# A change to a kernel

A Trainium2 kernel in raw Bass. Each change is traced through the code before it is run; then its result is given, and at the end why.

## The inputs

From the reference program:

~~~python
D_MODEL = 2048
BATCH = 1
SEQ = 256
DEPTH = 1
DILATED_GROUPS = ((128, 1), (512, 4), (2048, 16))
N_ATTN_GROUPS = len(DILATED_GROUPS)
HEADS_PER_GROUP = 4
HEAD_DIM = 128
N_ATTN_HEADS = N_ATTN_GROUPS * HEADS_PER_GROUP
QKV_W = N_ATTN_HEADS * HEAD_DIM
ATTN_OUT = HEADS_PER_GROUP * HEAD_DIM
REL_BUCKETS = 32
REL_MAX_DIST = 2048
D_INNER = 2 * D_MODEL
SSM_HEAD_DIM = 64
SSM_HEADS = D_INNER // SSM_HEAD_DIM
SSM_GROUPS = 8
HEADS_PER_SSM_GROUP = SSM_HEADS // SSM_GROUPS
D_STATE = 128
CONV_K = 4
CHUNK = 128
CONV_DIM = D_INNER + 2 * SSM_GROUPS * D_STATE
D_FF = ((8 * D_MODEL // 3 + 255) // 256) * 256
SPLITS = (QKV_W, QKV_W, QKV_W, D_INNER, CONV_DIM, SSM_HEADS, D_MODEL, D_MODEL)
N_IN = sum(SPLITS)
EPS = 1e-6
BRANCH_WIDTH = D_MODEL // 2
N_BRANCH = 3
PLE_DIM = 256
NORM_EPS = 1e-6
LRU_BLOCK = 64
LRU_BLOCKS = BRANCH_WIDTH // LRU_BLOCK
CONV_WIDTH = 4
LRU_C = 8.0
NSA_HEADS = BRANCH_WIDTH // HEAD_DIM
NSA_KV_HEADS = 2
CMP_BLOCK = 32
CMP_STRIDE = 16
def setup_inputs(seed=0):
    out = dict(first_inputs(seed))
    for name, value in second_inputs(seed + 1).items():
        if name != "x":
            out[name + "_2"] = value
    return out
def setup_inputs(seed=0):
    import zlib
    import numpy as np
    out = dict(_drawn_inputs(seed))
    spreads = {}
    factors = {'b_mod': 3.621,
     'conv_b': 8.0,
     'd_skip': 4.404,
     'ssm_norm_w': 3.161,
     'conv_b_2': 2.744,
     'lru_ba_2': 52.161,
     'lru_bx_2': 22.084,
     'cmp_pos_2': 8.0,
     'nsa_q_gain_2': 8.0,
     'nsa_k_gain_2': 8.0,
     'fox_q_gain_2': 8.0,
     'fox_k_gain_2': 8.0}
    for name, (base, spread) in spreads.items():
        noise = np.random.default_rng([zlib.crc32(name.encode()), seed]).standard_normal(out[name].shape)
        drawn = base * np.exp(spread * noise) if base else spread * noise
        out[name] = jnp.asarray(drawn.astype(out[name].dtype))
    for name, factor in factors.items():
        out[name] = (out[name] * factor).astype(out[name].dtype)
    return out
~~~

## The kernel

This version passes the check below. Parts that the changes do not touch are left out, as marked.

~~~python
from contextlib import ExitStack
import numpy as np
import concourse.bass as bass
from concourse import mybir
F32 = mybir.dt.float32
F32R = mybir.dt.float32r
ALU = mybir.AluOpType
ACT = mybir.ActivationFunctionType
AX = mybir.AxisListType
P = 128
S = 256
D = 2048
DT = D // P
# ... lines 14 to 19 left out
PHASES = [
    ("ple", 2, 8), ("qs", 12, 12), ("qkv", 24, 24), ("dt", 1, 1), ("gs", 16, 16),
    ("ssm0", 40, 40), ("sp0", 16, 16), ("ssm1", 40, 40), ("sp1", 16, 16),
    ("ap", 4, 8), ("ga", 16, 16), ("wo", 16, 16),
    ("fi", 88, 88), ("fo", 64, 16),
    ("lx", 8, 8), ("lg", 8, 8), ("bf", 1, 1), ("nq", 20, 20), ("cmp", 8, 2), ("bra", 24, 32),
    ("ng", 8, 8), ("fx", 24, 24), ("brb", 24, 32), ("fg", 8, 8), ("brc", 24, 32),
    ("w2", 16, 16), ("pg", 16, 16),
]
C0, E0 = {}, {}
_c = _e = 0
for _n, _k, _r in PHASES:
    C0[_n], E0[_n] = _c, _e
    _c, _e = _c + _k, _e + _r
CHUNKS = _c
KFO = 11
NFO = 64
CST = [
    ("c", 16), ("bmod", 96), ("n1", 16), ("n2", 16), ("fin", 16), ("cw", 48 * 4), ("cb", 48),
    ("dtb", 1), ("alog", 1), ("dsk", 32), ("ssmn", 32), ("rel", 12),
    ("b2", 125), ("cw2", 32), ("cb2", 8), ("ba", 8), ("bx", 8), ("lam", 8), ("pos", 64),
# ... lines 41 to 55 left out
def first_and_second_block(nc, w16, w11, wm, cst_d, onehot, xt, pt, wab, cw2, out):
    ctx = ExitStack()
    with ctx:
# ... lines 59 to 61 left out
        def sb(name, shape, offset, dt=F32):
            return nc.alloc_sbuf_tensor_at(name, shape, dt, offset=offset)
# ... lines 64 to 87 left out
        def C(name, a=0, n=1):
            return cst[:, CO[name] + a:CO[name] + a + n]
        def Cd(name, a):
            return cst[:, CO[name] + a:CO[name] + a + 1]
        ident = C("ident", 0, 128)
# ... lines 93 to 108 left out
        qkv = sb("qkv", [P, 36, S], W)
# ... lines 110 to 156 left out
        x2T = sb("x2T", [P, DT, S], W + 49152)
# ... lines 158 to 163 left out
        tm2 = sb("tm2", [P, 4, S], W + 98304)
# ... lines 165 to 178 left out
        nk = sb("nk", [P, 20, S], R2)
# ... lines 180 to 193 left out
        fx = sb("fx", [P, 24, S], R2)
# ... lines 195 to 205 left out
        x1f_d = nc.dram_tensor("x1f_d", [P, DT * S], F32, kind="Internal").ap()
# ... lines 207 to 216 left out
        shaped = sem("shaped")
# ... lines 218 to 234 left out
        acts_ok = sem("acts_ok")
# ... lines 236 to 254 left out
        x1_st, x2_in = sem("x1_st"), sem("x2_in")
# ... lines 256 to 264 left out
        yb_ok = sem("yb_ok")
        zf_ok, gn_mm, gn_ok = sem("zf_ok"), sem("gn_mm"), sem("gn_ok")
        kp_ok, cw2_in, kc_mm, kc_ev = sem("kp_ok"), sem("cw2_in"), sem("kc_mm"), sem("kc_ev")
        hq, hm, hv, hr = sem("head_squares"), sem("head_sum"), sem("head_recip"), sem("head_root")
        hn_ok = sem("head_normed")
        ln_ok = sem("logs_taken")
        hct_mm, hct_ev = sem("hidden_turned"), sem("hidden_moved")
        tm_free = sem("tm_free")
# ... lines 273 to 279 stand in the diff
        YB = (3, 4, 0, 1)
        XT = (1, 5, 3, 4)
        B2, _b = {}, 0
        for name, n in (("lx", 8), ("lg", 8), ("mga", 16), ("bf", 1), ("nq", 20), ("ng", 8), ("mgb", 16),
                        ("fx", 24), ("fg", 8), ("mgc", 16)):
            B2[name] = _b
            _b += n
        NSA_N = [0, 2, 4, 6, 12, 16]
        BATCH = [(kind, 4 * g, q) for g in range(2) for q in (1, 0) for kind in range(3)]
        BATCH += [(3, 4 * g, q) for g in range(2) for q in (1, 0)]
        NSA_B = 12
        RIDES = {b: [2 * b + 2, 2 * b + 3] for b in range(10)} | {10: [22], 11: [23]}
        RIDES |= {NSA_B + b: [4 * b + n for n in range(4)] for b in range(4)}
# ... lines 293 to 306 stand in the diff
                    REGION.append((2 + i, 0))
                elif triple:
                    REGION.append(((e + 1) % 2 if t == 0 else E0[name] % 2, 1 if t == 2 else 0))
# ... lines 310 to 316 stand in the diff
        def acc_of(e):
            bank, half = REGION[e]
            if bank >= 2:
                return pw[:, bank - 2, :]
            return accp[:, bank, :] if WIDE[e] else accp[:, bank, half * S:half * S + S]
        def out_of(n):
            by_dve, count = FREED[n - 1]
            return (summed if by_dve else evac), count
# ... lines 325 to 328 left out
        for n0, c0, k, per in ((8, C0["qkv"] + 2, 16, 1.4), (12, C0["sp0"] + 4, 12, 1), (15, C0["sp1"] + 4, 12, 1), (18, C0["ga"] + 2, 4, 3),
                               (19, C0["wo"] + 2, 4, 2), (20, C0["fi"] + 10, 16, 4)):
            for i in range(k):
                MPIECE.setdefault(c0 + int(i * per), []).append(int(4 * n0) + i)
        MWAIT = {C0["sp0"] + 3: (grp, 5), C0["sp1"] + 3: (grp, 9), C0["fi"] + 3: (used, 2 * C0["fi"])}
# ... lines 334 to 338 left out
        for m in range(32):
            on_dve = m >= 8 and m % 4 < 2
            _d += on_dve
            MBY.append((on_dve, _d, m + 1 - _d))
# ... lines 343 to 356 left out
        def _(sp):
            sp.dma_start(cst[:, :], cst_d).then_inc(cst_in, 16)
            def piece(m):
# ... lines 360 to 363 left out
                if 6 <= m < 32:
                    on_dve, by_dve, by_pe = MBY[m - 6]
                    sp.wait_ge(mod_used_d if on_dve else mod_used, by_dve if on_dve else by_pe)
                b = MORDER[m // 4]
                sp.dma_start(mod_slot(m), wm[one(b), m % 4].rearrange("a p k n -> p (a k) n")).then_inc(mod_landed(m)[0], 16)
            def load(c):
# ... lines 370 to 376 left out
                elif C0["fo"] <= c < C0["lx"]:
                    n = c - C0["fo"]
                    sp.dma_start(raw[:, c % 4, 0:KFO, :], w11[n:n + 1].rearrange("a p k n -> p (a k) n")).then_inc(raw_in[c % 4], 16)
                else:
                    n = c if c < C0["fo"] else c - NFO
# ... lines 382 to 393 left out
            for c in range(C0["qkv"], CHUNKS):
# ... lines 395 to 399 left out
            for n in range(4):
# ... lines 401 to 403 left out
                sp.dma_start(out[:, n * 4 * S:(n + 1) * 4 * S],
                             x2T[:, 4 * n:4 * n + 4, :].rearrange("p k n -> p (k n)")).then_inc(out_st, 16)
# ... lines 406 to 408 left out
        def _(pe):
            def chunk(c, e, rhs, nk=16, start=True, stop=True, after=None):
                if start:
                    pe.wait_ge(*out_of(after or e - 1))
                pe.wait_ge(lo_done, c + 1)
                for k in range(nk):
                    x2 = rhs(k)
                    wh, wl = whi[:, c % 4, k, :], wlo[:, c % 4, k, :]
                    first, last = start and k == 0, stop and k == nk - 1
                    mm = product(acc_of(e), wh, wl, x2, first, last, WIDE[e])
                    if k == 7 or k == nk - 1:
# ... lines 420 to 449 left out
            def leads(c, e, ready, hi, lo, n, rms, quarters_of=None):
                for i in range(4):
                    acc = acc_of(e + i)
                    pe.wait_ge(lo_done, c + i + 1)
                    for k in range(16):
# ... lines 455 to 464 left out
                        elif quarters_of == i and k in (3, 11):
                            mm.then_inc(lead_q, 1)
            def triple(c, e, n, after):
                pe.wait_ge(*out_of(after))
# ... lines 469 to 500 left out
            def halves(c, e, rhs, kts, ms=1, hs=range(2), last=1):
                pe.wait_ge(lo_done, c + 1)
                for h in hs:
                    n = 8 // kts // ms
                    for r in range(n):
                        eh = e + (h * n + r)
                        if eh >= 2:
                            pe.wait_ge(*out_of(eh - 1))
# ... lines 509 to 530 left out
            for q in range(4):
# ... lines 532 to 541 left out
                if q == 0:
                    pe.wait_ge(*out_of(8))
# ... lines 544 to 551 left out
            for c in range(C0["qkv"], C0["gs"]):
                e = E0["qkv"] + c - C0["qkv"]
                chunk(c, e, acts, after={E0["qkv"]: E0["qs"] + 6, E0["qkv"] + 1: E0["qs"] + 8}.get(e))
                if c in MSUM:
                    mod_block(MSUM[c])
            pe.wait_ge(*out_of(E0["qs"] + 12))
            pe.wait_ge(oneh_in, 16)
            pe.wait_ge(mod_ok, 12)
            for g in range(3):
                mm = pe.matmul(pw[0:4, g, :], C("rel", 4 * g, 4)[0:33, :], oneh[0:33, g, :], start=True, stop=True)
# ... lines 562 to 565 left out
            for n in range(6):
                if n >= 2:
                    pe.wait_ge(tp_ev, n - 1)
                for m in range(2):
                    for t in range(2):
                        mm = pe.transpose(pw[:, 4 + n % 2, (2 * m + t) * P:(2 * m + t + 1) * P],
                                          qkv[:, 24 + 2 * n + m, t * P:(t + 1) * P], ident)
                mm.then_inc(tp_mm, 1)
            def logits(u):
                j, q = UNITS[u]
                nk = P * (q + 1)
# ... lines 577 to 581 left out
                for g in range(3):
                    mm = pe.matmul(flat[:, g * S:g * S + nk], qkv[:, 4 * g + j, q * P:(q + 1) * P],
# ... lines 584 to 677 left out
            def opened(h):
                c0, e0 = C0[f"sp{h}"], E0[f"sp{h}"]
                for i in range(3):
                    if i < 2:
                        pe.wait_ge(*out_of(e0 + i - 1))
# ... lines 683 to 713 left out
            for c in range(4):
                pe.wait_ge(lo_done, C0["ap"] + c + 1)
                for h in range(2):
                    e = E0["ap"] + 2 * c + h
                    pe.wait_ge(*out_of(e - 1))
# ... lines 719 to 727 left out
            eight("wo", merged, late(merged, 15, acts_ok, 2))
            leads(C0["fi"], E0["fi"], 0, lambda k: uh2[k // 8][:, k % 8, :], lambda k: ul2[k // 8][:, k % 8, :], SW,
                  lambda: rms_summed(2, S))
            triple(C0["fi"] + 4, E0["fi"] + 4, 1, E0["fi"])
            for c in range(C0["fi"] + 7, C0["fo"]):
                chunk(c, E0["fi"] + c - C0["fi"], acts, after=E0["fi"] + 5 if c == C0["fi"] + 7 else None)
                if c in MSUM:
                    mod_block(MSUM[c])
            def down(i):
                for m in range(2):
                    for q in range(4):
                        rhs = lambda k, q=q: hid2[:, KFO * q + k]
                        if i == 0 and m == 0 and q == 3:
                            rhs = late(rhs, KFO - 1, acts_ok, 4)
                        chunk(C0["fo"] + 4 * m + q + 8 * i, E0["fo"] + m + 2 * i, rhs,
                              nk=KFO, start=q == 0, stop=q == 3)
# ... lines 744 to 752 left out
            def branch_chunk(ph, n):
                c, e = C0["br" + ph] + n, E0["br" + ph] + n // 3 * 4 + n % 3
# ... lines 755 to 757 left out
                def rhs(k):
                    if n == 2 and ph == "a" and k == 0:
                        pe.wait_ge(acts_ok, 7)
                    if n == 2 and ph == "b" and k == 0:
                        pe.wait_ge(yb_ok, 8)
                    if n == 2 and ph == "c":
                        pe.wait_ge(yb_ok, 8 + k + 1)
# ... lines 765 to 768 left out
            triple(C0["lx"] + 4, E0["lx"] + 4, 2, E0["lx"])
# ... lines 770 to 808 left out
            for j in range(8):
# ... lines 810 to 812 left out
                if j % 4 == 0:
                    pe.wait_ge(*out_of(e - 1))
# ... lines 815 to 822 left out
            pe.wait_ge(*out_of(E0["cmp"] + 2))
# ... lines 824 to 836 left out
            transposes([nk[:, n, :] for n in (14, 15, 18, 19)], 6)
            head_sum(6, 30)
            branch_chunk("a", 1)
            def att_logits(b):
# ... lines 841 to 847 left out
                for r in range(4):
# ... lines 849 to 851 left out
                    qq = (fx if kind == 3 else nk)[:, h, q * P:(q + 1) * P]
                    kk = (kcT[:, 15 * kv:15 * kv + 15], nk[:, 12 + kv, 0:n], nk[:, 16 + kv, 0:n], fx[:, 8 + h, 0:n])[kind]
# ... lines 854 to 868 left out
            def att_values(b):
# ... lines 870 to 875 left out
                for r in range(4):
                    o = pw[:, 4, r * P:(r + 1) * P]
                    ts = range(q + 1 if kind else 1)
                    for t in ts:
                        if kind == 0:
                            l, x = vcn[0:15, kv, :], pT2[0:15, b % 2, 2 * r, :]
                        elif kind == 3:
# ... lines 883 to 902 left out
            for c in range(8):
                chunk(C0["ng"] + c, E0["ng"] + c, acts)
            for c in range(25):
                if c < 24:
                    chunk(C0["fx"] + c, E0["fx"] + c, acts)
                if c == 1:
                    pe.wait_ge(zf_ok, 2)
                    pe.wait_ge(aF, 8 + sum(x < NSA_B for x in CLOSED))
                    for t in range(2):
                        mm = pe.transpose(pw[:, 4, t * P:(t + 1) * P], zf[:, t * P:(t + 1) * P], ident)
                    mm.then_inc(gn_mm, 1)
# ... lines 914 to 920 stand in the diff
                branch_chunk("b", n)
            for c in range(8):
                chunk(C0["fg"] + c, E0["fg"] + c, acts)
            for n in range(24):
# ... lines 925 to 927 left out
            sixteen("w2", merged2, late(merged2, 15, acts_ok, 8), {8: lambda: rms_summed(4, S, sqF[:, 0, :])})
            pe.wait_ge(h_ok, 1)
            sixteen("pg", acts, late(acts, 15, h_ok, 2))
        @block.scalar
        def _(act):
            def hi(c):
# ... lines 934 to 938 left out
                k = KFO if C0["fo"] <= c < C0["lx"] else 16
# ... lines 940 to 942 left out
            def take(c, e, out, func=ACT.Copy, n=S, rows=P, **kw):
                act.wait_ge(used, 2 * (c + SHARED[e]) + 2)
                bank, half = REGION[e]
                act.activation(out, accp[0:rows, bank, half * S:half * S + n], func, **kw).then_inc(evac, 1)
# ... lines 947 to 950 left out
            def inverse_root(o, v, t, scale=1.0, bias=None):
                kw = {} if bias is None else {"bias": bias}
# ... lines 953 to 963 left out
            act.activation(cact[:, :], C("c", 0, 16), ACT.Silu).then_inc(cact_ok, 1)
            act.wait_ge(x_in, 16)
            act.activation(sqX[:, 8:16, :], xT[:, 8:16, :], ACT.Square).then_inc(e_sq, 1)
            for n in range(2):
                act.activation(nudge[:, n:n + 1], C("c", n, 1), ACT.Copy).then_inc(silu_d, 1)
            act.activation(nudge[:, 2:3], C("c"), ACT.Copy).then_inc(s0_ev, 1)
# ... lines 970 to 989 left out
            for q in range(4):
# ... lines 991 to 995 left out
                if q == 0:
                    embed_take(1, 1)
                    act.wait_ge(*out_of(8))
# ... lines 999 to 1002 left out
            hi(C0["qkv"])
            for g in range(3):
                act.wait_ge(used, 2 * (C0["qs"] + 9 + g) + 2)
                for i in range(4 * g, 4 * g + 4):
                    act.activation(qkv[:, i, :], QACC[i], ACT.Copy).then_inc(evac, 1)
                if g == 0:
                    hi(C0["qkv"] + 1)
            for c in range(C0["qkv"], C0["dt"]):
# ... lines 1011 to 1017 left out
            act.activation(aneg[0:64, :], C("alog")[0:64, :], ACT.Exp).then_inc(spe, 1)
# ... lines 1019 to 1024 left out
            def gs_take(c):
# ... lines 1026 to 1028 left out
                take(C0["gs"] + c, E0["gs"] + c, gsb[:, c % 8, :], ACT.Sigmoid)
                if c % 4 == 3:
                    n = c // 4
                    act.wait_ge(*out_of(E0["gs"] + c + 1))
# ... lines 1033 to 1045 left out
            def bias(u):
                j, q = UNITS[u]
                nk = P * (q + 1)
                src = bass.AP(tensor=bw_d.tensor, offset=bw_d.offset + j * P * 1536 + 255 - P * q,
                              ap=[[1535, P], [512, 3], [1, nk]])
                act.dma_start(biasT[:, u % 2, :, 0:nk], src).then_inc(bias_in[u % 2], 16)
            gs_take(1)
            act.wait_ge(brow_st, 80)
            bias(0)
# ... lines 1055 to 1058 left out
            for u in range(8):
                if u + 1 < 8:
                    if u:
                        act.wait_ge(aA, u)
                    bias(u + 1)
                j, q = UNITS[u]
                act.wait_ge(aA, u + 1)
                act.activation(lgt[:, u % 2, 0:3, 0:P * (q + 1)], lgt[:, u % 2, 0:3, 0:P * (q + 1)], ACT.Exp,
                               bias=nmx[:, u % 2, 0:1], accum_out=sums[:, u % 2, 0:1]).then_inc(aX, 1)
# ... lines 1068 to 1078 left out
            def group(i, h, gg):
# ... lines 1080 to 1084 left out
                for j in range(10):
# ... lines 1086 to 1088 left out
                    if 1 <= j <= 6:
                        act.wait_ge(conv_d, 6 * g + 2 + j)
                        o = bct[:, gg, j - 1, :] if j <= 2 else xs[:, gg, j - 3, :]
                        act.activation(o, cv[:, (j - 1) % 2, :], ACT.Silu).then_inc(silu_d, 1)
                    if j == 2:
# ... lines 1094 to 1096 left out
                        for r in range(8):
                            for t in range(2):
                                act.activation(dec[:, r, t, :], acb[:, r, t, :], ACT.Relu, scale=-1.0, bias=acn[:, t, one(g * 8 + r)])
# ... lines 1100 to 1108 left out
                    if j < 6:
                        act.wait_ge(conv_d, 6 * g + 1 + j)
                        take(c, e, ub[:, j % 2, 3:259])
# ... lines 1112 to 1114 left out
                    else:
                        if j == 6:
                            act.wait_ge(grp, g + 1)
                        take(c, e, sz[:, j - 6, :], ACT.Silu)
# ... lines 1119 to 1125 left out
            def shape(e, buf, func, **kw):
                act.wait_ge(*out_of(e + 1))
                act.activation(buf, buf, func, **kw).then_inc(shaped, 1)
# ... lines 1129 to 1156 left out
            for i in range(4):
# ... lines 1158 to 1160 left out
                for j in range(4 * i, 4 * i + 4):
# ... lines 1162 to 1164 left out
                    take(C0["ga"] + j, E0["ga"] + j, tm[:, j % 4, :], ACT.Sigmoid)
# ... lines 1166 to 1168 left out
            def unnormed(j):
                act.wait_ge(*out_of(E0["wo"] + j + 1))
                act.activation(sqw[:, j % 2, :], x1[:, j, :], ACT.Square)
                act.activation(uh2[j // 8][:, j % 8, 0:S], x1[:, j, :], ACT.Copy, scale=gain2[:, one(j)]).then_inc(u_hi, 1)
            for j in range(16):
                split_hi(C0["wo"] + j + 1)
                if j:
                    unnormed(j - 1)
            hi(C0["fi"] + 2)
# ... lines 1178 to 1181 left out
            hi(C0["fi"] + 3)
            log_root(2, rstd[:, :], xq[:, 1, :], xq[:, 0, :])
            for n in range(4, 8):
                hi(C0["fi"] + n)
                hi_quarter(n, nx)
            for j in range(2 * FF_T):
                if j >= 6:
                    split_hi(C0["fi"] + j + 1)
                if j % 2 == 0:
                    if j < 4:
                        shape(E0["fi"] + j, tf[:, j, :], ACT.Silu, bias=spl[:, 1 + j:2 + j])
                    else:
                        shape(E0["fi"] + j, tf[:, j % 4, :], ACT.Silu)
# ... lines 1195 to 1199 left out
            def out_tile(n):
                act.wait_ge(*out_of(E0["fo"] + n + 1))
                act.activation(act_hi[:, n, :], xr[:, n % 4, :], ACT.Copy, scale=lcon[:, n // 8, n % 8:n % 8 + 1]).then_inc(u_hi, 1)
                act.dma_start(x1f_d[:, wide(n, S)], xr[:, n % 4, :]).then_inc(x1f_st, 16)
# ... lines 1204 to 1207 left out
            for n in range(16):
                if n < 14:
                    x1_tile(n + 2)
                for q in range(4):
                    split_hi(C0["fo"] + 4 * n + q + 1)
# ... lines 1213 to 1223 left out
                if n == 8:
                    hi(C0["lx"] + 6)
            hi(C0["lx"] + 7)
            def branch_take(ph, n):
# ... lines 1228 to 1249 stand in the diff
                if j >= 6:
                    hi(C0["lg"] + j - 6)
                act.wait_ge(post, j - 2)
                take(C0["lx"] + j, E0["lx"] + j, ub2[:, j % 4, 3:259], ACT.Identity, bias=Cd("b2", B2["lx"] + j))
                if j == 6:
                    log_root(4, root3[:, :], stat[:, 0, :], stat[:, 3, :])
            for j in range(8):
# ... lines 1257 to 1269 left out
                take(c, e, gl[:, j, :], ACT.Silu, bias=C("b2", B2["lg"] + j))
                if j % 4 == 1:
# ... lines 1272 to 1274 left out
                    for t in range(4):
                        act.activation(lr[:, t, :], pw[:, t, 0:S], ACT.Sigmoid, bias=C("ba", 4 * i + t))
                        ins = act.activation(li[:, t, :], pw[:, t, S:2 * S], ACT.Sigmoid, bias=C("bx", 4 * i + t))
# ... lines 1278 to 1282 left out
            take(c, e, zf[:, :], ACT.Identity, bias=C("b2", B2["bf"]))
            hi(C0["nq"] + 1)
            act.wait_ge(*out_of(E0["bf"] + 1))
            act.activation(zf[0:24, :], zf[0:24, :], ACT.Sigmoid).then_inc(zf_ok, 1)
# ... lines 1287 to 1290 left out
            def head_root(n, o, v, t, cols):
# ... lines 1292 to 1295 left out
                act.activation(v, pw[:, 5, 0:cols], ACT.Identity, scale=1.0 / P, bias=spl[:, 7:8]).then_inc(hv, 1)
# ... lines 1297 to 1299 left out
            for c in range(20):
# ... lines 1301 to 1303 left out
                if c - 2 in NSA_N:
                    if c == 2:
                        act.wait_ge(lru_y, 2)
                    act.wait_ge(*out_of(E0["nq"] + c))
                    head_squares(NSA_N.index(c - 2), two(nk, c - 2))
                take(C0["nq"] + c, E0["nq"] + c, nk[:, c, :], ACT.Identity, bias=C("b2", B2["nq"] + c))
            act.dma_start(cw2s[:, :, :, :], cw2).then_inc(cw2_in, 16)
            for j in range(8):
                split_hi(C0["cmp"] + j + 1)
                if j % 4 == 3:
                    c, e = C0["cmp"] + j, E0["cmp"] + j // 4
                    take(c, e, hct[0:30, j // 4, :], ACT.Silu, n=256, rows=30)
# ... lines 1316 to 1330 left out
            def attention(b0, b1, ph):
                for b in range(b0, b1):
# ... lines 1333 to 1336 left out
                    for r in range(4):
                        kw = {"accum_out": sums[:, b % 2, r:r + 1]} if kind else {}
                        ins = act.activation(l[:, r, 0:n], l[:, r, 0:n], ACT.Exp, bias=nmx[:, b % 2, r:r + 1], **kw)
# ... lines 1340 to 1349 left out
                                   ACT.Copy).then_inc(aC, 1)
            attention(0, NSA_B, "a")
            for t in range(8):
                gate_take("ng", t)
                if t == 2:
# ... lines 1355 to 1373 stand in the diff
                branch_take("b", n)
            for t in range(8):
                gate_take("fg", t)
            act.wait_ge(yb_ok, 16)
            act.wait_ge(x1f_st, 256)
            act.dma_start(x2T[:, :, :].rearrange("p k n -> p (k n)"), x1f_d).then_inc(x2_in, 16)
            for n in range(24):
                branch_take("c", n)
            act.wait_ge(acts_ok, 8)
            act.dma_start(eT[:, :, :].rearrange("p k n -> p (k n)"), e_d).then_inc(e_in, 16)
            for j in range(16):
                split_hi(C0["w2"] + j + 1)
                if j == 3:
                    act.wait_ge(e_in, 16)
                    act.activation(sqF[:, :, :], eT[:, :, :], ACT.Square).then_inc(e_sq, 1)
                if j == 10:
                    root(5, rstd[:, :], sqF[:, 0, :])
            for j in range(16):
                split_hi(C0["pg"] + j + 1)
                shape(E0["pg"] + j, tm2[:, j % 4, :], ACT.Sigmoid)
        @block.vector
        def _(dve):
            def lo(c):
# ... lines 1397 to 1399 left out
                k = KFO if C0["fo"] <= c < C0["lx"] else 16
# ... lines 1401 to 1404 left out
            def add(c, e, out):
                dve.wait_ge(used, 2 * c + 2)
                dve.tensor_reduce(out, acc_of(e).rearrange("p (a n) -> p n a", a=2), AX.X, ALU.add).then_inc(summed, 1)
# ... lines 1408 to 1473 left out
            def mod_finish(n):
                dve.wait_ge(mod_mm, n + 1)
                b = MORDER[n]
                dve.tensor_tensor(modT[:, 4 * b:4 * b + 4], pw[:, 5, 0:4], C("bmod", 4 * b, 4), ALU.add).then_inc(mod_ok, 1)
# ... lines 1478 to 1545 left out
            for q in range(4):
# ... lines 1547 to 1550 left out
                modulate(q, xT, gain1, C("n1", 0, 16), 0, 16)
                low_quarter(q, xT)
                if q == 3:
                    dve.drain().then_inc(acts_ok, 1)
# ... lines 1555 to 1560 left out
            lo(C0["qkv"])
            lo(C0["qkv"] + 1)
            for c in range(C0["qkv"], C0["dt"]):
                split_lo(c + 1)
                ride(c)
                e = E0["qkv"] + c - C0["qkv"]
                add(c, e, qkv[:, 12 + c - C0["qkv"], :])
# ... lines 1568 to 1571 left out
            dve.tensor_scalar(dtr[:, :], dtr[:, :], C("dtb")[0:64, :], None, ALU.add)
            dve.drain()
            dve.wait_ge(*out_of(E0["gs"]))
# ... lines 1575 to 1586 left out
            def biased(u):
                j, q = UNITS[u]
                nk = P * (q + 1)
# ... lines 1590 to 1595 left out
                flat = pw[:, 0:2, :].rearrange("p b n -> p (b n)")[:, 0:768].rearrange("p (g n) -> p g n", g=3)[:, :, 0:nk]
                l = lgt[:, u % 2, 0:3, 0:nk]
                dve.scalar_tensor_tensor(l, flat, ATT_SCALE, biasT[:, u % 2, :, 0:nk], ALU.mult, ALU.add)
# ... lines 1599 to 1647 left out
            def group(i, h, gg):
# ... lines 1649 to 1652 left out
                def convolve(j):
                    dve.wait_ge(*out_of((E0[ph] + 10 * gg + j + 20 * i) + 1))
# ... lines 1655 to 1704 left out
                dve.wait_ge(*out_of((E0[ph] + 10 * gg + 9 + 20 * i) + 1))
# ... lines 1706 to 1738 left out
            dve.tensor_scalar(lcon[:, 0, :], C("lam", 0, 8), -1.0, None, ALU.mult)
# ... lines 1740 to 1746 left out
            def gate_a(m):
                dve.wait_ge(*out_of(E0["ga"] + m + 1))
# ... lines 1749 to 1765 left out
            dve.drain().then_inc(acts_ok, 1)
            def scale_shift(h, t):
                dve.scalar_tensor_tensor(gain2[:, t], modT[:, 64 + t.start:64 + t.stop], 1.0, C("n2", t.start, t.stop - t.start), ALU.add, ALU.mult)
# ... lines 1769 to 1783 left out
            for j in range(16):
                c, e = C0["wo"] + j, E0["wo"] + j
# ... lines 1786 to 1800 left out
            lo(C0["fi"] + 2)
# ... lines 1802 to 1804 left out
            lo(C0["fi"] + 3)
# ... lines 1806 to 1822 left out
            lo(C0["fi"] + 4)
            low_fi(0)
            normed_fi(1)
            lo(C0["fi"] + 5)
            low_fi(1)
            lo(C0["fi"] + 6)
# ... lines 1829 to 1831 left out
            lo(C0["fi"] + 7)
            low_fi(3)
            for j in range(4):
                a = acc_of(E0["fi"] + j)
                dve.wait_ge(used, 2 * (C0["fi"] + j) + 2)
                dve.tensor_tensor(tf[:, j, :], a[:, 0:S], rstd[:, :], ALU.mult)
                dve.tensor_reduce(spl[:, 1 + j:2 + j], a[:, S:S + 2], AX.X, ALU.add).then_inc(summed, 1)
            dve.drain().then_inc(acts_ok, 1)
            def hidden(f):
                dve.wait_ge(shaped, SH0["fi"] + f + 1)
# ... lines 1842 to 1851 left out
            for j in range(2 * FF_T):
                c, e = C0["fi"] + j, E0["fi"] + j
# ... lines 1854 to 1860 left out
                elif j >= 4:
# ... lines 1862 to 1868 left out
            dve.drain().then_inc(acts_ok, 1)
            dve.memset(ssum[:, :, :], 0.0)
            dve.tensor_tensor(lcon[:, 0:2, :].rearrange("p a k -> p (a k)"), C("fin", 0, 16), C("ln2", 0, 16), ALU.mult)
# ... lines 1872 to 1877 left out
            for n in range(16):
                for q in range(4):
                    c = C0["fo"] + 4 * n + q
# ... lines 1881 to 1885 left out
                add_scaled(c, E0["fo"] + n, xr[:, n % 4, :], modT[:, 80 + n:81 + n])
# ... lines 1887 to 1908 left out
            def lead_out(j):
# ... lines 1910 to 1913 left out
                dve.tensor_scalar(u, u, Cd("b2", B2["lx"] + j), None, ALU.add)
# ... lines 1915 to 1938 left out
            for _ in range(2):
                dve.drain().then_inc(acts_ok, 1)
# ... lines 1941 to 1951 left out
            for j in range(8):
                if j >= 3:
                    lo(C0["lg"] + j - 3 if j < 6 else C0["lg"] + 3) if j < 7 else None
                if j >= 4:
                    dve.wait_ge(*out_of(E0["lx"] + j + 1))
# ... lines 1957 to 1960 left out
            for i in range(2):
# ... lines 1962 to 1980 left out
                for t in range(4):
                    g = gl[:, 4 * i + t, :]
                    dve.wait_ge(*out_of(E0["lg"] + 4 * i + t + 1))
                    dve.tensor_tensor(g, g, lt[:, t, :], ALU.mult)
                    dve.drain()
                    ins = pair(yb_hi[:, 4 * i + t, :], yb_lo[:, 4 * i + t, :], g)
                ins.then_inc(lru_y, 1)
                if i == 0:
                    lo(C0["lg"] + 8)
# ... lines 1990 to 2001 stand in the diff
                            dve.drain()
                            dve.tensor_tensor(o if ph == "c" else accM[:, m, :], o, accM[:, m, :], ALU.add)
                        if ph == "c":
                            dve.drain()
                            ins = pair(m2_hi[:, m, :], m2_lo[:, m, :], o)
# ... lines 2007 to 2011 left out
            dve.tensor_scalar(C("gnq"), C("gnq"), ATT_SCALE, None, ALU.mult)
            dve.tensor_scalar(C("gfq"), C("gfq"), ATT_SCALE, None, ALU.mult)
# ... lines 2014 to 2019 left out
            def block_tokens():
                for x in range(2):
                    for v in range(2):
                        src = nk[:, 8 + 2 * x + v, :].rearrange("p (c t) -> p t c", t=16)
                        for r in range(2):
                            dve.tensor_tensor(kp[:, x, 16 * r:16 * r + 16, 15 * v:15 * v + 15], src[:, :, r:r + 15],
                                              C("pos", 32 * x + 16 * r, 16).rearrange("p (t a) -> p t a", a=1).to_broadcast([P, 16, 15]),
# ... lines 2027 to 2030 left out
            for c in range(2, 20):
                split_lo(C0["nq"] + c + 1)
                if c - 3 in NSA_N:
                    n = NSA_N.index(c - 3)
                    head_norm(n, two(nk, c - 3), C("gnq") if n < 4 else C("gnk"))
# ... lines 2036 to 2038 left out
                if c == 12:
                    dve.wait_ge(*out_of(E0["nq"] + 12))
# ... lines 2041 to 2053 left out
            dve.scalar_tensor_tensor(kcT[:, :], kcT[:, :], C("gnk"), kcs[:, 1, :], ALU.mult, ALU.mult)
            dve.drain().then_inc(hn_ok, 1)
            def att_bias(b):
# ... lines 2057 to 2063 left out
                mask = (C("tri", 0, 256) if q else C("tri", 128, 128)) if kind else C("cmask", 15 * q, 15)
# ... lines 2065 to 2073 left out
            def att_scale(b):
# ... lines 2075 to 2079 left out
                if kind == 0:
                    dve.tensor_tensor(l, l, C("cmask", 30 + 15 * q, 15).rearrange("p (a n) -> p a n", a=1).to_broadcast([P, 4, 15]), ALU.mult)
# ... lines 2082 to 2094 left out
            def att_moved(b):
                kind, h0, q = BATCH[b]
                if kind < 2:
                    return
                dve.wait_ge(aO, 8 + b + 1)
# ... lines 2100 to 2106 stand in the diff
                pair(yb_hi[:, t, :], yb_lo[:, t, :], src[:, t, :]).then_inc(yb_ok, 1)
            def attention(b0, b1, ph):
                att_bias(b0)
                for b in range(b0, b1):
                    if b + 1 < b1:
# ... lines 2112 to 2121 left out
            for t in range(8):
                if t != 3:
                    split_lo(C0["ng"] + t + 1)
# ... lines 2125 to 2128 left out
                gated("ng", nk, t)
                if t == 2:
                    split_lo(C0["ng"] + t + 2)
                    softplus(zf[f, :], [sft[f, k, :] for k in (0, 1, 2, 3)], sft[f, 4, :], 4, cut=False)
                    dve.tensor_scalar(sft[f, 4, :], sft[f, 4, :], -1.0, None, ALU.mult)
                    dve.memset(sft[f, 0, :], 1.0)
                    dve.drain()
                    dve.tensor_tensor_scan(zf[f, :], sft[f, 0, :], sft[f, 4, :], 0.0, ALU.mult, ALU.add)
# ... lines 2137 to 2142 stand in the diff
                if 3 <= c < 19 and c % 2:
                    n = (c - 3) // 2
                    head_norm(7 + n, two(fx, 2 * n), C("gfq") if n < 4 else C("gfk"))
            attention(NSA_B, len(BATCH), "b")
            for n in range(16, 24):
                branch_post("b", n)
            for t in range(8):
                split_lo(C0["fg"] + t + 1)
# ... lines 2151 to 2156 stand in the diff
                    for k in range(n // 3 * 2, n // 3 * 2 + 2):
                        dve.scalar_tensor_tensor(x2T[:, k, :], x2T[:, k, :], C("fin", k), root3[:, :], ALU.mult, ALU.mult)
            dve.drain().then_inc(acts_ok, 1)
            for j in range(16):
                c, e = C0["w2"] + j, E0["w2"] + j
# ... lines 2162 to 2172 left out
                add_onto(c, e, x2T[:, j, :])
                dve.drain()
                ins = pair(act_hi[:, j, :], act_lo[:, j, :], x2T[:, j, :])
                if j >= 14:
                    ins.then_inc(h_ok, 1)
            def finish(m):
                o = t3[:, m % 2, :]
                dve.scalar_tensor_tensor(o, eT[:, m, :], C("pleg", m), rstd[:, :], ALU.mult, ALU.mult)
                dve.wait_ge(shaped, SH0["pg"] + m + 1)
                dve.drain()
                dve.tensor_tensor(o, o, tm2[:, m % 4, :], ALU.mult)
                dve.drain()
                dve.tensor_tensor(x2T[:, m, :], x2T[:, m, :], o, ALU.add)
                if m % 4 == 3:
                    dve.drain().then_inc(out_ok, 1)
            for j in range(16):
                c, e = C0["pg"] + j, E0["pg"] + j
                split_lo(c + 1)
                add(c, e, tm2[:, j % 4, :])
# ... lines 2192 to 2194 left out
def tiles(w, kt=16):
    k, m = w.shape
    return w.reshape(k // P // kt, kt, P, m // P, P).transpose(3, 0, 2, 1, 4)
def padded(w, cols):
    out = np.zeros((w.shape[0], cols), w.dtype)
    out[:, :w.shape[1]] = w
# ... lines 2201 to 2203 left out
def feature_major(x):
    return np.ascontiguousarray(x.T.reshape(-1, P, x.shape[0]).transpose(1, 0, 2))
# ... lines 2206 to 2217 left out
def pack(a):
# ... lines 2219 to 2221 left out
    chunks.append(tiles(padded(w_in[:, 14848:14912], P)))
    chunks.append(tiles(w_in[:, 16960:19008]))
    tz, tx = tiles(w_in[:, 4608:8704]), tiles(w_in[:, 8704:14848])
    sp = f("w_ssm_proj")[0]
    for h in range(2):
        for g in range(4 * h, 4 * h + 4):
            chunks += [tx[32 + g:33 + g], tx[40 + g:41 + g], tx[4 * g:4 * g + 4], tz[4 * g:4 * g + 4]]
        chunks.append(tiles(sp[2048 * h:2048 * h + 2048]))
    ap = f("w_attn_proj")[0].reshape(4, P, 4, 4, P)
    chunks.append(ap.transpose(2, 1, 3, 0, 4).reshape(4, 1, P, 16, P))
    chunks.append(tiles(w_in[:, 14912:16960]))
    chunks.append(tiles(f("w_out")[0]))
    ff = tiles(f("w_ffn_in")[0])
    chunks.append(np.stack([ff[0:FF_T], ff[FF_T:]], 1).reshape(2 * FF_T, 1, P, 16, P))
    w2 = f("w_in_2")[0]
    b2 = f("b_in_2")[0]
    o2, at2 = {}, 0
    for name, n in (("lx", 1024), ("lg", 1024), ("q", 1024), ("kv", 1536), ("bg", 24), ("ng", 1024),
                    ("fx", 3072), ("ff", 8), ("fg", 1024), ("mg", 6144)):
        o2[name] = slice(at2, at2 + n)
        at2 += n
    mg = [slice(o2["mg"].start + 2048 * b, o2["mg"].start + 2048 * b + 2048) for b in range(3)]
    def gates(v):
        out = np.zeros(v.shape[:-1] + (P,), v.dtype)
# ... lines 2246 to 2251 left out
    def merged(b):
        gate, proj = tiles(w2[:, mg[b]]), branch(b)
        return np.stack([gate[0::2], gate[1::2], proj[:, None]], 1).reshape(24, 1, P, 16, P)
    hidden = f("cmp_w1_2")[0].reshape(8, 8, P, 256).transpose(0, 2, 1, 3).reshape(8, 1, P, 16, P)
    chunks += [tiles(w2[:, o2["lx"]]), tiles(w2[:, o2["lg"]]),
               tiles(gates(w2)), tiles(w2[:, o2["q"]]), tiles(w2[:, o2["kv"]]), hidden, merged(0),
               tiles(w2[:, o2["ng"]]), tiles(w2[:, o2["fx"]]), merged(1),
               tiles(w2[:, o2["fg"]]), merged(2),
# ... lines 2260 to 2265 left out
    def put(name, v):
        v = np.asarray(v)
        cst[:v.shape[0], CO[name]:CO[name] + v.shape[1]] = v
# ... lines 2269 to 2281 left out
    order = [b2[o2["lx"]], b2[o2["lg"]], b2[mg[0]], gates(b2), b2[o2["q"]], b2[o2["kv"]], b2[o2["ng"]],
             b2[mg[1]], b2[o2["fx"]], b2[o2["fg"]], b2[mg[2]]]
    put("b2", per_tile(np.concatenate(order)))
# ... lines 2285 to 2310 left out
def kernel(**inputs):
# ... lines 2312 to 2317 left out
    args = [nc.dram_tensor(k, arrays[k].shape, _mybir.dt.float32, kind="ExternalInput").ap() for k in _NAMES]
    args.append(nc.dram_tensor("out_dram", (P, DT * S), _mybir.dt.float32, kind="ExternalOutput").ap())
# ... lines 2320 to 2323 left out
~~~

## The check

Each version is built for the chip and then run in the instruction-level simulator with its race detector on. The run must end, and the outputs must be finite and agree with the reference within bounds. A version can fail by a data race, a semaphore race, a deadlock, NaN or inf, wrong values, a read of memory that it has not written, or a refusal by the build. The simulator fills memory that was never written with NaN and refuses most reads of bytes that still belong to an earlier tile.

## Change 1, to the kernel above

~~~diff
--- before.py
+++ after.py
@@ -273,7 +273,7 @@
         p_ok, p_land, h_ok = sem("p_ok"), sem("p_land"), sem("h_ok")
         e_sq, e_st, e_in = sem("squares"), sem("e_stored"), sem("e_loaded")
         SH0, _p = {}, 0
-        for name, n in (("fi", 44), ("pg", 16)):
+        for name, n in (("fi", 44), ("bra", 16), ("ng", 8), ("fx", 24), ("brb", 16), ("fg", 8), ("brc", 16), ("pg", 16)):
             SH0[name] = _p
             _p += n
         NMOD1 = 8
@@ -293,14 +293,14 @@
         CLOSED = [n for n, b in enumerate(BATCH) if b[0] >= 2]
         UNITS = [(j, q) for j in range(4) for q in (1, 0)]
         GS = [[3 + 2 * u, 4 + 2 * u] if u < 5 else [8 + u] for u in range(8)]
-        SUMS = ("qkv", "dt", "sp0", "sp1", "wo", "fi", "fo", "w2", "pg")
+        SUMS = ("qkv", "dt", "sp0", "sp1", "wo", "fi", "fo", "ng", "fx", "fg", "w2", "pg")
         LEADS = ("lx", "fi")
         FREED, WIDE, REGION, SHARED, _n = [], [], [], [], {True: 0, False: 0}
         for name, _, r in PHASES:
             for i in range(r):
                 lead, t = name in LEADS and i < 4, i - 4 if name in LEADS and 4 <= i < 7 else None
                 triple = t is not None
-                by_dve = lead or name in SUMS or name[:2] == "br" and i % 4 >= 2
+                by_dve = lead or name in SUMS or name[:2] == "br"
                 _n[by_dve] += 1
                 e = len(FREED)
                 if lead or name in ("sp0", "sp1") and i == 2:
@@ -310,7 +310,7 @@
                 else:
                     REGION.append((e % 2, 0))
                 SHARED.append(1 if t == 1 else 0)
-                WIDE.append(name in SUMS and not triple and not lead)
+                WIDE.append(name[:2] == "br" and i % 4 < 2 or name in SUMS and not triple and not lead)
                 FREED.append((by_dve, _n[by_dve]))
         QBANKS = (pw[:, 1, :], pw[:, 2, :], accp[:, 0, :], accp[:, 1, :], pw[:, 3, :], pw[:, 4, :])
         QACC = [b[:, wide(h, S)] for b in QBANKS for h in range(2)]
@@ -914,7 +914,7 @@
                 if 2 <= c < 18 and c % 2 == 0:
                     head_sum(6 + c // 2)
                 if c >= 18 and c % 2 == 0:
-                    pe.wait_ge(*out_of(E0["fx"] + c))
+                    pe.wait_ge(shaped, SH0["fx"] + c)
                     transposes([fx[:, c - 2, :], fx[:, c - 1, :]], c // 2 - 1)
             attention(NSA_B, len(BATCH), "b")
             for n in range(16, 24):
@@ -1228,22 +1228,10 @@
                 split_hi(C0["br" + ph] + n + 1)
                 if n % 3 < 2:
                     m = n // 3 * 2 + n % 3
-                    if m >= 4:
-                        act.wait_ge(*out_of(E0["br" + ph] + (m - 4) // 2 * 4 + 2 + m % 2 + 1))
-                    elif m == 0 and ph == "a":
-                        act.wait_ge(acts_ok, 7)
-                    elif m == 0:
-                        act.wait_ge(yb_ok, 8 if ph == "b" else 16)
-                    take(C0["br" + ph] + n, E0["br" + ph] + n // 3 * 4 + n % 3, tm2[:, m % 4, :], ACT.Sigmoid,
-                         bias=C("b2", B2["mg" + ph] + m))
+                    shape(E0["br" + ph] + n // 3 * 4 + n % 3, tm2[:, m % 4, :], ACT.Sigmoid, bias=C("b2", B2["mg" + ph] + m))
             def gate_take(ph, t):
                 split_hi(C0[ph] + t + 1)
-                done = 8 if ph == "fg" else 0
-                if t == 0:
-                    act.wait_ge(*out_of(E0["brb" if ph == "fg" else "bra"] + 32))
-                if t >= 4:
-                    act.wait_ge(yb_ok, done + t - 3)
-                take(C0[ph] + t, E0[ph] + t, tm2[:, t % 4, :], ACT.Silu, bias=C("b2", B2[ph] + t))
+                shape(E0[ph] + t, tm2[:, t % 4, :], ACT.Silu, bias=C("b2", B2[ph] + t))
             act.wait_ge(pad_ok, 1)
             act.dma_start(wabs[:, :, :, :], wab[:, 0:4]).then_inc(wab_in, 16)
             for j in range(4, 8):
@@ -1355,19 +1343,18 @@
                     act.wait_ge(spx, 2)
                     act.activation(sft[32:40, 1, :], sft[32:40, 0, :], ACT.Exp, scale=-1.0).then_inc(spe, 1)
             split_hi(C0["fx"] + 1)
-            act.wait_ge(yb_ok, 8)
             for c in range(25):
                 if 0 < c < 24:
                     split_hi(C0["fx"] + c + 1)
                 if 3 <= c < 19 and c % 2:
                     head_root(7 + (c - 3) // 2, hr_[:, :], hv_[:, :], he_[:, :], 512)
                 if 2 <= c < 18 and c % 2 == 0:
-                    act.wait_ge(*out_of(E0["fx"] + c))
+                    act.wait_ge(shaped, SH0["fx"] + c)
                     head_squares(6 + c // 2, two(fx, c - 2))
                 if c >= 19 and c % 2:
                     copy_out(8 + (c - 19) // 2, vn3[:, :, c - 19:c - 17, :])
                 if c < 24:
-                    take(C0["fx"] + c, E0["fx"] + c, fx[:, c, :], ACT.Identity, bias=C("b2", B2["fx"] + c))
+                    shape(E0["fx"] + c, fx[:, c, :], ACT.Identity, bias=C("b2", B2["fx"] + c))
             copy_out(11, vn3[:, :, 6:8, :])
             attention(NSA_B, len(BATCH), "b")
             for n in range(16, 24):
@@ -1990,12 +1977,14 @@
             dve.drain().then_inc(acts_ok, 1)
             def branch_post(ph, n):
                 split_lo(C0["br" + ph] + n + 1)
+                if n % 3 < 2:
+                    add(C0["br" + ph] + n, E0["br" + ph] + n // 3 * 4 + n % 3, tm2[:, (n // 3 * 2 + n % 3) % 4, :])
                 if n % 3 == 2:
                     for h in range(2):
                         m = n // 3 * 2 + h
                         e = E0["br" + ph] + n // 3 * 4 + 2 + h
                         o = accM[:, m, :] if ph == "a" else t3[:, h, :]
-                        dve.wait_ge(*out_of(e - 1))
+                        dve.wait_ge(shaped, SH0["br" + ph] + m + 1)
                         dve.wait_ge(used, 2 * (C0["br" + ph] + n) + h + 1)
                         dve.tensor_tensor(o, acc_of(e), tm2[:, m % 4, :], ALU.mult).then_inc(summed, 1)
                         if ph != "a":
@@ -2100,7 +2089,12 @@
                 dve.tensor_copy((fx if kind == 3 else nk)[:, h0:h0 + 4, q * P:(q + 1) * P],
                                 pw[:, 4, :].rearrange("p (r n) -> p r n", r=4)).then_inc(aF, 1)
             def gated(ph, src, t):
-                dve.wait_ge(*out_of(E0[ph] + t + 1))
+                if t < 8:
+                    add(C0[ph] + t, E0[ph] + t, tm2[:, t % 4, :])
+                t -= 1
+                if t < 0:
+                    return
+                dve.wait_ge(shaped, SH0[ph] + t + 1)
                 dve.drain()
                 dve.tensor_tensor(src[:, t, :], src[:, t, :], tm2[:, t % 4, :], ALU.mult)
                 dve.drain()
@@ -2137,6 +2131,9 @@
                     dve.drain().then_inc(zf_ok, 1)
             for c in range(24):
                 split_lo(C0["fx"] + c + 1)
+                if c == 0:
+                    gated("ng", nk, 8)
+                add(C0["fx"] + c, E0["fx"] + c, fx[:, c, :])
                 if c == 3:
                     dve.wait_ge(gn_mm, 2)
                     dve.tensor_copy(cn[:, :, :], pw[:, 4, 0:S].rearrange("p (t n) -> p t n", t=2)[:, :, 32:40]).then_inc(gn_ok, 1)
@@ -2151,6 +2148,8 @@
                 gated("fg", fx, t)
             for n in range(24):
                 branch_post("c", n)
+                if n == 0:
+                    gated("fg", fx, 8)
                 if n == 2:
                     dve.wait_ge(x2_in, 16)
                 if n % 3 == 2:
~~~

### Trace

1. Hunks in order.
- SH0: `shaped` counts now run through fi, bra, ng, fx, brb, fg, brc and pg.
- SUMS, by_dve: ng, fx, fg and the br results with i % 4 < 2 are released by `summed` instead of `evac`.
- WIDE: br results with i % 4 < 2, and ng, fx, fg, take a whole accp bank.
- PE, fx loop: the wait before the transposes becomes `shaped >= SH0["fx"] + c`.
- ACT `branch_take`, `gate_take`: `take` and its guards on tm2 become `shape` in place.
- ACT, fx loop: `act.wait_ge(yb_ok, 8)` goes; `shape` works on fx[:, c, :].
- DVE `branch_post`: adds to tm2, then waits on `shaped`.
- DVE `gated`: adds tile t, then finishes tile t-1, so it needs a closing call with t = 8.
- DVE, fx loop: closing ng call at c == 0, then `add` into fx[:, c, :].
- DVE, brc loop: closing fg call `gated("fg", fx, 8)` after `branch_post("c", 0)`.

2. Do the `shaped` totals match ACT's order? fi gives 44, so SH0 is bra 44, ng 60, fx 68, brb 92, fg 108, brc 116, pg 132. ACT runs attention "a" with its rides, eight ng takes, the fx loop, attention "b" with brb, eight fg takes, brc, then pg. Each br phase shapes only when n % 3 < 2, which is 16 times in 24. The counts agree, and `finish` at pg reads the moved base through the same table.

3. Does `summed` rise in FREED order? In br, n=0 adds e+0, n=1 adds e+1, n=2 makes two increments for e+2 and e+3. n=3 continues at e+4, and n=23 ends with e+30 and e+31. In ng, t=0..7 adds once each; the call with t=8 fails `if t < 8` and adds nothing. fx adds once for each of 24 trips. The fg closing call also adds nothing, so its place inside brc does not disturb brc's order. Closed.

4. Banks. `acc_of` for a WIDE result is `accp[:, bank, :]`, 512 fp32, exactly one 2 KiB bank. `add` reduces the two halves of 256 columns. The start of chunk e waits `out_of(e - 1)`, that is FREED[e-2], the previous holder of bank e % 2. The projection halves of br remain narrow and use both banks alternately. DVE reads a single PSUM operand in each `add`, which is legal, and writes SBUF. Closed for the printed `chunk`; the body of `branch_chunk` is partly left out.

5. tm2 in br. At n=0 DVE adds into tm2[:, 0], at n=1 into tm2[:, 1]. ACT `shape` waits `out_of(e + 1)`, which is FREED[e], so the sum has landed. At n=2 DVE waits `shaped` for m=0 and m=1 before multiplying. At n=6 the add to slot 0 is for m=4; m=0 was consumed by DVE at n=2. DVE is now both the writer and the final reader of a slot, with ACT between them by `summed` and `shaped`. The removed `acts_ok` 7 guarded ACT's overwrite; that signal comes from DVE, ahead of the new write in its own queue. What else occupied tm2's bytes at W + 98304 is left out, so that part stays unproved.

6. fx over nk. Both begin at R2. Is nk[:, 7] consumed before its bytes become fx? At c=0 DVE performs `gated("ng", nk, 8)`, which finishes t=7, before `add(..., fx[:, 0, :])`. Tiles 0 to 6 were finished during ng. Earlier PE use is behind the `used` wait of the fx chunk. ACT writes only after DVE's add. That replaces the removed `yb_ok` 8 for the printed nk reads.

7. fx readers. At c=2 ACT waits shaped >= 70, which means fx[:, 0] and fx[:, 1]. At c=18 PE waits 86, and at c=24 it waits 92: always tiles c-2 and c-1. DVE's `head_norm` at c=3 follows the squares, sum and root chain, whose ACT squares follow that shaped wait. ACT reaches shape(c-1) before waiting for c, so there is no self-block. The last v transposes at c=24 need shape 23, issued on ACT's trip c=23. Closed.

8. ng closing across engines. Does delaying its eighth `yb_ok` block anyone? DVE's fx trip 0 first calls `split_lo(C0["fx"] + 1)`. ACT issues `split_hi(C0["fx"] + 1)` ahead of the loop, and its `yb_ok` 8 wait was removed. DVE can pass to the closing call. No cycle here.

9. fg closing, same question. On DVE, fg t=0 adds 0 and returns before any `yb_ok` increment. At t=1 it finishes tile 0, giving 9. At t=7 it adds tile 7 and finishes tile 6, giving 8 + 7 = 15. The sixteenth increment must come from `gated("fg", fx, 8)`, placed after the whole of `branch_post("c", 0)`.

10. What does that `branch_post` need? Its first line is `split_lo(C0["br" + ph] + n + 1)`, here chunk brc+1. The low part is the remainder after the high part that ACT makes, so it needs ACT's work on brc+1. On ACT, fg t=7 calls `split_hi(C0["fg"] + 8)`, which is brc+0. The next ACT line is the unchanged `act.wait_ge(yb_ok, 16)`. The x2T load and `branch_take("c", 0)`, whose first line is `split_hi(C0["brc"] + 1)`, come after it.

11. The cycle is therefore: ACT holds at yb_ok 15 of 16; DVE holds at the low split of brc+1, waiting for ACT's high split; the sixteenth increment lies behind DVE's hold. PE can run chunk brc+0, whose low part was made at fg t=7, but PE does not increment `yb_ok`. The Trainium skill, "Inside one NeuronCore" in the architecture page, states that each engine has its own instruction stream and synchronizes through semaphores, so neither blocked stream can skip its wait.

12. Could another producer supply the increment or the high split? LRU results signal `lru_y`, not `yb_ok`. PE's waits for phase c run `8 + k + 1` up to 16 for k=7, which confirms 16 as the last of fg. The printed high-split calls reach brc+1 only in `branch_take("c", 0)`. The bodies of `split_hi` and `split_lo` are left out; the names whi, wlo and the paired call sites carry the dependence. Before the change, DVE finished tile 7 inside the fg loop, so 16 came before brc and the ACT wait was harmless.

13. Ranking. The fg/brc cycle holds on every schedule. The only earlier doubt is unseen aliasing under tm2 or fx rows 20 to 23, where DVE now writes instead of ACT; no printed line shows a conflict. The forecast is a hang on entering brc, ACT waiting for `yb_ok` 16 and DVE for the high part of chunk brc+1.

Verdict before the run: it deadlocks (chance of passing: 4 in 100).

### Result

The version deadlocked.

~~~text
DeadlockException: Deadlock detected!
simulate(): machine quiescent with 7 timeline(s) still parked — deadlock:
  Core 0: DVE waits for ACT, ACT waits for DVE.
  Core 0: DVE is stuck at I-32400 (TensorTensor, kernel.py:1388): hi_done (Sem104) is 490 and must be >= 491. ACT I-26987 (Activation, kernel.py:940) would add 1, but comes 3 instructions after I-26983, where ACT is stuck; 53 more instructions would add to it.
  Core 0: ACT is stuck at I-26983 (EventSemaphore, just before kernel.py:1366): yb_ok (Sem221) is 15 and must be >= 16. DVE I-32409 (TensorTensor, kernel.py:1408) would add 1, but comes 7 instructions after I-32400, where DVE is stuck.
  Core 0: PE is stuck at I-21870 (EventSemaphore, just before kernel.py:430): lo_done (Sem105) is 490 and must be >= 491. DVE I-32400 (TensorTensor, kernel.py:1388) would add 1, but DVE is stuck at it; 53 more instructions would add to it.
  Core 0: PL is stuck at I-33002 (EventSemaphore): barrier_Pool_Activation_PE_DVE_SP_gather (Sem96) is 0 and must be >= 4. ACT I-32993 (Drain, just after kernel.py:1128) would add 1, but comes 149 instructions after I-26983, where ACT is stuck; 3 more instructions would add to it.
  Core 0: SP is stuck at I-1422 (DMACopy, kernel.py:382): used (Sem106) is 980 and must be >= 982. PE I-21901 (Matmult, kernel.py:432) would add 1, but comes 24 instructions after I-21870, where PE is stuck; 107 more instructions would add to it.
~~~

## Trying a fix

Steps 9 to 11 found this. `yb_ok` stands at 15 of 16 on ACT, while DVE sits in the low split of chunk brc+1 with `hi_done` at 490 of 491. The repair must deliver the sixteenth increment before DVE enters `branch_post("c", 0)`.

~~~diff
--- before.py
+++ after.py
@@ -2147,8 +2147,7 @@
                 split_lo(C0["fg"] + t + 1)
                 gated("fg", fx, t)
+            gated("fg", fx, 8)
             for n in range(24):
                 branch_post("c", n)
-                if n == 0:
-                    gated("fg", fx, 8)
                 if n == 2:
                     dve.wait_ge(x2_in, 16)
~~~

The closing call needs only `shaped` for fg tile 7. ACT reaches that shape before its wait for `yb_ok` 16, and DVE has already added the tile, so the cycle opens. The closing call adds nothing to `summed`, so every count stays. The ng closing call already ran through. What remains is a fault first met in brc, w2 or pg, or wrong values at the end; the same pattern in brb ran without complaint. Chance of passing: 88 in 100.

The patched version passed the check.

The pass confirms that the `fg` closing call completes without brc and that no later fault follows in the simulator; the patched version was not run on a chip. It cures the fault and gives up only DVE's placing of tile 7 after the first brc post. The try's "low split of chunk brc+1" is likely brc+2 (the split bodies are left out), and "before DVE enters" is stricter than needed: ACT's high split ahead of its wait would also do.

## Why change 1 failed

An increment that another engine awaits must not lie behind work which that engine issues only after the wait. The rule comes from the code and the message.

Before the change, DVE finished tile 7 inside the `fg` loop, after `split_lo(C0["fg"] + 8)`, whose high part ACT makes before its wait. The Trainium skill's architecture page gives each engine its own instruction stream, synchronized by semaphores, so a chip would hang too (not run).

The trace in hindsight. The forecasts were right, of the hang and of the patched version's pass. Step 9's count and the cycle of steps 10 and 11 decided it, apart from the chunk that they name.

The chunk is wrong in four steps. The sum of `PHASES` puts `C0["brc"]` at 488, and PE's `pe.wait_ge(lo_done, c + 1)` makes 491 likely chunk 490, brc+2. The calls `split_hi(C0["wo"] + j + 1)` followed by `hi(C0["fi"] + 2)` also show `split_hi` working one chunk ahead of its argument. Step 10, "needs ACT's work on brc+1", should be brc+2. Step 11, "the low split of brc+1", is brc+2; PE had also run brc+1, since `used` 980 is 2 × 490, and the low part made at t=7 was brc+1's. Step 12, "reach brc+1 only in `branch_take("c", 0)`": `split_hi(C0["fg"] + 8)` reaches it. Step 13, "high part of chunk brc+1", is brc+2.

These steps rested on the left-out split bodies. The doubt about tm2 aliasing in steps 5 and 13 concerns lines that the patched version keeps; its pass shows no fault in the simulator and proves nothing for a chip.

To carry over. When a software pipeline delays a tile's completion past its loop, find each wait for the final count on other engines. Check that neither the closing call nor anything ahead of it in its engine's stream needs what those engines issue after that wait.
